# A change to a kernel

A Trainium2 kernel in raw Bass. Each change is traced through the code before it is run; then its result is given, and at the end why.

## The inputs

From the reference program:

~~~python
D_MODEL = 1024
BATCH = 1
SEQ = 256
DEPTH = 1
CHUNK = 64
N_META = 16
BLOCK = math.gcd(N_META, CHUNK)
N_MIXERS = 2
N_LAYERS_A = (DEPTH + N_MIXERS - 1) // N_MIXERS
N_LAYERS_B = DEPTH // N_MIXERS
EPS = 1e-6
D_FF = 2816
A_HEADS = 8
A_DK = D_MODEL // 2 // A_HEADS
A_DV = D_MODEL // A_HEADS
A_CONV = 4
A_QK = A_HEADS * A_DK
A_V = A_HEADS * A_DV
A_COLS = 2 * A_QK + 2 * A_V + 2 * A_HEADS
B_HEADS = 8
B_DK = 128
B_DV = D_MODEL // B_HEADS
B_F = B_HEADS * B_DK
B_I = B_HEADS * B_DV
B_COLS = 2 * B_F + 2 * B_I
DEPTH_2 = 2
HEAD_DIM = 64
N_ATT_HEADS = 8
ATT_WIDTH = N_ATT_HEADS * HEAD_DIM
N_CONV_GROUPS = 8
CONV_WIDTH = 512
MIX_WIDTH = ATT_WIDTH + CONV_WIDTH
IN_COLS = 4 * ATT_WIDTH + 4 * CONV_WIDTH
CONV_K = 3
DILATED_CONFIGS = ((128, 1), (512, 4), (2048, 16))
NUM_BUCKETS = 32
MAX_DISTANCE = 1024
Q_BLOCK = 128
_drawn_inputs = setup_inputs
def setup_inputs(seed=0):
    out = dict(first_inputs(seed))
    for name, value in second_inputs(seed + 1).items():
        if name != "x":
            out[name + "_2"] = value
    return out
def setup_inputs(seed=0):
    import zlib
    import numpy as np
    out = dict(_drawn_inputs(seed))
    spreads = {}
    factors = {'a_conv_b': 3.932, 'rel_bias_2': 3.425, 'post_norm_g_2': 4.11}
    for name, (base, spread) in spreads.items():
        noise = np.random.default_rng([zlib.crc32(name.encode()), seed]).standard_normal(out[name].shape)
        drawn = base * np.exp(spread * noise) if base else spread * noise
        out[name] = __import__('jax').numpy.asarray(drawn.astype(out[name].dtype))
    for name, factor in factors.items():
        out[name] = (out[name] * factor).astype(out[name].dtype)
    return out
~~~

## The kernel

This version passes the check below. Parts that the changes do not touch are left out, as marked.

~~~python
from contextlib import ExitStack
import numpy as np
import concourse.bass as bass
from concourse import mybir
F32 = mybir.dt.float32
F32R = mybir.dt.float32r
ALU = mybir.AluOpType
ACT = mybir.ActivationFunctionType
AX_X = mybir.AxisListType.X
P = 128
D = 1024
KT = D // P
S = 256
NMETA = 16
T = S + NMETA
# ... lines 16 to 18 left out
NH = 8
EPS = 1e-6
NEG = -1.0e30
CH = 1024
# ... lines 23 to 26 left out
NADA = 48
# ... lines 28 to 37 left out
C_ID = 0
# ... lines 39 to 49 left out
def shape_constants():
# ... lines 51 to 59 left out
    mult = (np.abs(rel) <= 64).astype(np.float64) + (rel % 4 == 0) + (rel % 16 == 0)
    lm = np.where(mult > 0, np.log(np.maximum(mult, 1.0)), NEG)
    tab = np.zeros((NH, 512), np.float32)
# ... lines 63 to 66 left out
        self.handle, self.count, self.at = handle, 0, {}
def tick(signal, event):
    signal.count += 1
    signal.at[event] = signal.count
    return signal.handle, 1
class Silent:
    def same(self, *_, **__):
        return self
# ... lines 75 to 81 stand in the diff
            return c.enter_context(nc.sbuf_tensor(name, shape, dt))
        NRAW, NW, NADR = 5, 5, 3
        sb("line_start", [P, 32])
# ... lines 85 to 87 left out
        hT = sb("hT", [P, KT, T])
        u1 = sb("u1", [P, KT, TP], F32R)
        u2 = sb("u2", [P, KT, TP], F32R)
        yg = sb("yg", [P, KT, T])
        sq = sb("sq", [P, 4, T])
        sqa = sb("sqa", [P, 3, T])
        pair = sb("pair", [P, 4, T])
# ... lines 95 to 101 left out
        tmp = sb("tmp", [P, 4, T])
# ... lines 103 to 111 left out
        rst = sb("rst", [P, 4])
# ... lines 113 to 117 left out
        ps = ctx.enter_context(nc.psum_tensor("ps", [P, 8, 512], F32))
        drt = nc.dram_tensor("bias_rows", [NH, 512], F32)
        rows_dr = nc.dram_tensor("weight_rows", [2, 2 * KT, P], F32)
        h1, h2, acc, adr, hf, si = [], [], [], [], [], []
        ax = None
        for n, row in ((T, TP), (S, S)):
# ... lines 124 to 128 left out
            acc.append(sb(f"acc_{n}", [P, 3072], F32, fx))
            adr.append(sb(f"adr_{n}", [P, NADR, CH], F32, fx))
            hf.append(sb(f"hf_{n}", [P, 2, n], F32, fx))
# ... lines 132 to 138 stand in the diff
                cv = sb("cv", [P, 2, T], F32, ax)
                qkA = sb("qk", [P, 8, T], F32, ax)
                vT = sb("vT", [P, 2, T], F32, ax)
                Vs = sb("Vs", [P, 3, NH, 130], F32, ax)
                SW = sb("SW", [P, 4, 640], F32, ax)
                ytm = sb("ytm", [P, 3, 2, P], F32, ax)
                og = sb("og", [P, NH, S], F32, ax)
                g8 = sb("g8", [8, 6, T], F32, ax)
                rows = sb("rows", [8, 3, S], F32, ax)
                nM3 = sb("nM3", [72, S], F32R, ax)
                hi_ = sb("hi_", [8, S], F32R, ax)
                e3 = sb("e3", [72, 8], F32R, ax)
# ... lines 151 to 156 stand in the diff
        sb("side0_shift", [P, 16], F32, fx)
        side = [sb("side0", [P, 4, 2, CH], F32R, fx)]
        fx.close()
        qk2 = []
        qk, Vt, sg, Sb, PT, st_, at_, cu, cw_, m1, m2 = ([] for _ in range(11))
        for l in range(2):
            lx = ExitStack()
# ... lines 164 to 187 left out
        ident = cs[:, C_ID:C_ID + 128]
        ones = cs[:, C_ONE:C_ONE + 128]
        mk = cs[:, C_MASK:C_MASK + 272]
        r0 = tmp[:, 2, :]
        zg = tmp[:, 0:2, :]
        btf = Bt[:, :, :].rearrange("p k t -> p (k t)")
        tb, brow = btf[0:NH, 0:512], btf[0:NH, 512:1024]
        bucket = bucket_of(np.arange(-255, 256))
        steps = [0] + [i for i in range(1, 511) if bucket[i] != bucket[i - 1]] + [512]
        gi, fx_, t1, t2, Fc, on = (g8[:, i, :] for i in range(6))
# ... lines 198 to 204 stand in the diff
        C_F, C_A = (0, 99), 66
        C_QK, C_G, C_V = (169, 209), (177, 217), ((162, 164, 166, 168), (202, 204, 206, 208))
        C_OUT = {"a": (*range(91, 99),), "f1": (*range(143, 162), 163, 165, 167), "l0": (*range(197, 202), 203, 205, 207), "l1": (*range(237, 245),)}
# ... lines 208 to 228 left out
        def half_row(x, t, hf):
            return x[:, 1024 * t + 512 * hf:1024 * t + 512 * hf + 512]
# ... lines 231 to 240 left out
        def signal(name):
            signals.append(Signal(ctx.enter_context(nc.semaphore(name))))
            return signals[-1]
        s_raw = [signal(f"raw_landed{i}") for i in range(NRAW)]
        s_adr = [signal(f"adr_landed{i}") for i in range(NADR)]
        s_x = [signal(f"x_landed{i}") for i in range(4)]
        s_vec, s_cst, s_msk, s_fold = signal("vec_landed"), signal("cst_landed"), signal("msk_landed"), signal("fold_landed")
        s_tab, s_rb, s_brow, s_btile = signal("tab_landed"), signal("rb_landed"), signal("bias_stored"), signal("bias_landed")
        s_rowt = signal("rows_made")
        s_out, s_rows, s_growl, s_g2l = signal("out_stored"), signal("rows_stored"), signal("grow_landed"), signal("g2row_landed")
# ... lines 251 to 257 stand in the diff
        s_sq, s_sqg, s_tanh, s_y1, s_m1 = signal("sq_made"), signal("sqg_made"), signal("tanh_made"), signal("y1_made"), signal("m1_made")
        s_zp, s_qkA, s_gact, s_sw, s_exp, s_osq = signal("zp_copied"), signal("qk_made"), signal("log_gate"), signal("sw_exp"), signal("exp_made"), signal("out_squared")
        s_qk1 = signal("layer_qk1_made")
        s_hsq, s_vrow0 = signal("h_squared"), signal("first_v_rows")
        s_split, s_u2, s_h2, s_y2 = signal("w2_made"), signal("u2_made"), signal("h2_made"), signal("y2_made")
        s_dz, s_wts, s_cact, s_gh, s_first, s_acc, s_part, s_mod = signal("dz_made"), signal("wts_made"), signal("cact_made"), signal("gh_made"), signal("x_squares"), signal("ada_added"), signal("ada_folded"), signal("mod_made")
        s_hy, s_stat, s_scaled, s_hd, s_tmp, s_G = signal("hy_made"), signal("norm_step"), signal("y_scaled"), signal("h_added_dve"), signal("tmp_made"), signal("gains_made")
# ... lines 265 to 267 left out
        s_eps, s_one, s_xacc, s_pow, s_bias, s_accy, s_accg = signal("eps_set"), signal("ones_set"), signal("x_sq_added"), signal("pow_made"), signal("bias_row"), signal("sq_added"), signal("sqg_added")
# ... lines 269 to 272 left out
        def at(s, event):
            return s.at.get(event, 1) if counting[0] else s.at[event]
        def read(key):
            b, k = bank[key]
            return s_bank[b].handle, k
        def reading(key):
            return s_bank[bank[key][0]].handle, 1
        def bank_of(key):
            return bank[key][0]
        def tensor(e):
            rot, spare, uses = [0], [], [0] * 8
            def place(key, b=None):
                if b is None:
                    b = spare.pop() if spare else rot[0] % 4
                    rot[0] += b < 4
                if uses[b]:
                    e.wait_ge(s_bank[b].handle, uses[b])
                uses[b] += 1
                bank[key] = (b, uses[b])
                return b
# ... lines 293 to 298 left out
            def block(key, c, x1, x2, n, mid=None, where=KT - 2):
                e.wait_ge(s_split.handle, c + 1)
                b = place(key)
                for kt in range(KT):
                    if mid and kt == where:
                        mid()
                    m = products(ps[:, b, 0:n], c, kt, x1[:, kt, :], x2[:, kt, :], kt == 0, kt == KT - 1)
                m.then_inc(*tick(s_proj, key))
                last_of[c] = key
            def dense(count, b=4):
                for _ in range(count):
                    e.matmul(ps[:, b, 0:256], dz[:, 0:128], dz[:, :], start=True, stop=True)
# ... lines 311 to 320 stand in the diff
                    e.wait_ge(*high(kt))
                    if last:
                        e.wait_ge(*low(kt))
                        for j, b in enumerate(b_):
                            if c + j == C_A:
                                w = PLACE[c][0][:, o:o + P]
                                e.matmul(ps[:, b, 0:n], w, x1[:, kt, :], start=False, stop=False)
                                m = e.matmul(ps[:, b, 0:n], w, x2[:, kt, :], start=False, stop=True)
                            else:
                                m = products(ps[:, b, 0:n], c + j, kt, x1[:, kt, :], x2[:, kt, :], False, True)
                            m.then_inc(*tick(s_proj, keys[j]))
                            last_of[c + j] = keys[j]
                        break
                    for j, b in enumerate(b_):
                        e.matmul(ps[:, b, 0:n], PLACE[c + j][0][:, o:o + P], x1[:, kt, :], start=i == 0, stop=False)
                        if c + j != C_A:
                            e.matmul(ps[:, b, 0:n], PLACE[c + j][1][:, o:o + P], x1[:, kt, :], start=False, stop=False)
                    e.wait_ge(*low(kt))
                    for j, b in enumerate(b_):
                        e.matmul(ps[:, b, 0:n], PLACE[c + j][0][:, o:o + P], x2[:, kt, :], start=False, stop=False)
                spare.append(7)
# ... lines 342 to 362 left out
            def first_stage():
                x1, x2 = u1[:, :, 0:T], u2[:, :, 0:T]
# ... lines 365 to 369 left out
                for kt in range(KT + 1):
                    if kt < KT:
                        e.wait_ge(s_u1.handle, at(s_u1, ("f0", kt)))
# ... lines 373 to 377 left out
                    if kt:
                        k = kt - 1
                        e.wait_ge(s_u2.handle, at(s_u2, ("f0", k)))
                        m = e.matmul(o, wa[:, k * P:k * P + P], x2[:, k, :], start=False, stop=kt == KT)
                m.then_inc(*tick(s_proj, ("in", 0, 0)))
# ... lines 383 to 392 left out
                m.then_inc(*tick(s_proj, ("in", 0, 1)))
# ... lines 394 to 402 left out
                def x_spread():
                    e.wait_ge(s_pow.handle, at(s_pow, ("r1", "x")))
# ... lines 405 to 409 left out
            def ffn_out(f, s, n):
                t, c = 0, C_F[f] + 2 * NF - 1
                for j in range(KT):
                    key = ("out", s, j)
                    b = place(key)
                    for kt in range(NF):
# ... lines 416 to 426 left out
                        if kt == NF - 1:
                            m.then_inc(*tick(s_proj, key))
                            last_of[c] = key
                        elif t % 8 == 7:
                            m.then_inc(*tick(s_proj, ("chunk", c)))
# ... lines 432 to 438 left out
                column_sums(7, sq[:, 3, :], n, W_FFN, SUM_Y, False, True).then_inc(*tick(s_colsum, ("sum", s)))
                e.wait_ge(s_hy.handle, at(s_hy, (s, "hy", 7)))
# ... lines 441 to 466 stand in the diff
                    m = e.transpose(ps[:, b, 128 * j:128 * j + 128], ygf[:, o:o + 128], ident)
                m.then_inc(*tick(s_utr, ("a", t, hf)))
            def rows_to_features(s, t, hf):
                l = LAYER[s]
                e.wait_ge(*((s_vrow1.handle, at(s_vrow1, (l, t))) if hf else (s_vrow0.handle, at(s_vrow0, (l, t)))))
                b = place(("ut", l, t, hf), bank_of(("tok", s, t, hf)))
# ... lines 473 to 475 left out
                m.then_inc(*tick(s_utr, (l, t, hf)))
            def mlstm():
                x1, x2 = u1[:, :, 0:T], u2[:, :, 0:T]
# ... lines 479 to 553 left out
            def second_stage():
                x1, x2 = u1[:, :, NMETA:T], u2[:, :, NMETA:T]
                def gate_step(b, kt, t, parts):
# ... lines 557 to 559 left out
                    for i in parts:
                        xx, ww = ((x1, a), (x1, bw), (x2, a))[i]
# ... lines 562 to 564 left out
                def gates_of(t, between):
                    b = place(("gtok", t), 5 + t)
                    for k4 in (0, 4):
# ... lines 568 to 575 left out
                        m.then_inc(*tick(s_proj, ("gtok", t, k4)))
# ... lines 577 to 593 left out
                for j in range(GATED):
                    block(("in", 1, 2 * j + 1), C_F[1] + GATED + j, x1, x2, S)
                    if j == 0:
                        gates_back(1)
                        e.wait_ge(s_pow.handle, at(s_pow, ("r2", "a", 1)))
# ... lines 599 to 601 left out
            def attention(l):
                x1, x2 = u1[:, :, NMETA:T], u2[:, :, NMETA:T]
                def scores(k):
                    e.wait_ge(*read(("qk", l, 4 + k)))
                    b_ = [place(("s", l, 2 * k + i), 4 + 3 * i) for i in range(2)]
# ... lines 607 to 630 left out
                def value_step(b, kt, t, parts):
# ... lines 632 to 634 left out
                    for i in parts:
                        xx, ww = ((x1, a), (x1, bw), (x2, a))[i]
# ... lines 637 to 639 left out
                def values_of(t, fill=0):
# ... lines 641 to 649 left out
                    m.then_inc(*tick(s_proj, ("V", l, t)))
# ... lines 651 to 669 left out
            def token_outputs(s, hook=None):
                n = STEPS[s]
                def products_of(i, t):
# ... lines 673 to 683 left out
                    for hf in range(2):
# ... lines 685 to 689 left out
                        e.matmul(out, y, a, start=False, stop=i == n - 1).then_inc(*tick(s_proj, ("tok", s, i, t, hf)))
# ... lines 691 to 693 left out
                for i in range(n):
                    if hook:
                        hook(i)
                    e.wait_ge(s_split.handle, C_OUT[s][i] + 1)
                    products_of(i, 0)
                    if i < early:
# ... lines 700 to 707 stand in the diff
                        h_to_features(0, 1)
                    products_of(i, 1)
                if s in LAYER:
# ... lines 711 to 722 left out
        def scalar(e):
            made = [0]
            def split_to(c):
                while made[0] <= min(c, NCHUNK - 1):
# ... lines 727 to 729 left out
                    if k in BEFORE:
                        e.wait_ge(s_proj.handle, at(s_proj, last_of[BEFORE[k]]))
# ... lines 732 to 735 left out
            def proj(key):
                e.wait_ge(s_proj.handle, at(s_proj, key))
            def out_of(key, n=S):
                return ps[:, bank_of(key), 0:n]
            def first_input():
                e.wait_ge(s_vec.handle, 16)
                e.activation(tmp[:, 0, 0:8], vc[:, V_C:V_C + 8], ACT.Tanh, scale=0.5).then_inc(*tick(s_tanh, "c"))
                split_to(0)
                for k in range(KT):
                    e.wait_ge(s_x[k // 2].handle, 16)
                    e.mul(u1[:, k, 0:T], hT[:, k, :], norm_gain(0, k)).then_inc(*tick(s_u1, ("f0", k)))
                split_to(1)
                for k in range(KT):
# ... lines 749 to 758 left out
                    e.activation(dst, hT[:, k, :], ACT.Square).then_inc(*tick(s_sq, ("x", k)))
# ... lines 760 to 776 left out
            def ffn_out(f, s, n):
                for j in range(KT):
# ... lines 779 to 782 left out
                    if j == 0:
# ... lines 784 to 786 left out
                        e.mul(y, src, gain).then_inc(*reading(key))
                    elif j < KT - 1:
# ... lines 789 to 794 left out
                        e.mul(y, src, gain).then_inc(*reading(key))
                    else:
# ... lines 797 to 799 left out
                        e.mul(y, src, gain).then_inc(*reading(key))
            def rows_of_gains(l):
                e.wait_ge(s_rowt.handle, at(s_rowt, l))
                if l == 0:
                    e.wait_ge(s_u2.handle, at(s_u2, ("a", KT - 1)))
# ... lines 805 to 812 stand in the diff
                        split_to(C_A + NW - 1)
            def mlstm():
# ... lines 815 to 817 left out
                for j in range(8):
# ... lines 819 to 825 left out
                    e.mul(cv[:, i, :], out_of(("qk", j), T), a_tap(3, j)).then_inc(*reading(("qk", j)))
# ... lines 827 to 859 left out
                def sums_over_keys(h):
# ... lines 861 to 863 left out
                    b = bank_of(("num", h))
                    e.mul(ytm[:, h % 3, 0, :], ps[:, b, 0:128], den[:, h % 3, 2:3])
                    m = e.mul(ytm[:, h % 3, 1, :], ps[:, b, 130:258], den[:, h % 3, 3:4])
# ... lines 867 to 872 stand in the diff
                weights(0)
                split_to(c + 18 + NW - 1)
# ... lines 875 to 950 left out
            def squares_of_rows(s, t, hf):
                proj(("tok", s, STEPS[s] - 1, t, hf))
                e.activation(half_row(ygf if s == "a" else hTf, t, hf), ps[:, bank_of(("tok", s, t, hf)), :], ACT.Square,
                             scale=TIMES[s] ** 0.5 / 32, accum_out=sums[:, 2 * t + hf:2 * t + hf + 1]).then_inc(*tick(s_osq, (s, t, hf)))
            def squares_of_h(s, t):
# ... lines 956 to 962 stand in the diff
                                 accum_out=sums[:, 4 + 2 * t + hf:5 + 2 * t + hf]).then_inc(*tick(s_hsq, (s, t, hf)))
            def weighed():
                s, c = "a", C_F[1]
                def upper(t, hf):
                    e.wait_ge(s_utr.handle, at(s_utr, (s, t, hf)))
# ... lines 968 to 971 left out
                def gates(t):
                    proj(("gtok", t, 4))
                    e.wait_ge(s_pow.handle, at(s_pow, ("r2", s, t)))
# ... lines 975 to 994 left out
                for i in range(2):
                    e.wait_ge(s_gtr2.handle, at(s_gtr2, 1))
                    e.copy(gate_cols[:, 512 * i:512 * i + 512], ps[:, bank_of(("gback", i)), :]).then_inc(*reading(("gback", i)))
            def next_input(s):
                l = LAYER[s]
                def rows(t):
                    squares_of_h(s, t)
                    e.wait_ge(s_hg.handle, at(s_hg, (l, t, 0)))
                    e.wait_ge(s_pow.handle, at(s_pow, ("r2", s, t)))
                    e.mul(vrow[:, 0:512], vrow[:, 0:512], rst2[:, t:t + 1]).then_inc(*tick(s_vrow0, (l, t)))
                def upper(t, hf):
                    e.wait_ge(s_utr.handle, at(s_utr, (l, t, hf)))
# ... lines 1007 to 1042 left out
        def vector(e):
# ... lines 1044 to 1053 left out
            def proj(key):
                e.wait_ge(s_proj.handle, at(s_proj, key))
            def out_of(key, n=S):
                return ps[:, bank_of(key), 0:n]
            def ada_step(f):
# ... lines 1059 to 1065 left out
                else:
                    e.wait_ge(s_acc.handle, at(s_acc, k - 3))
                    e.scalar_tensor_tensor(a, w, x, a, ALU.mult, ALU.add).then_inc(*tick(s_acc, k))
            def ada_fold(f, third):
# ... lines 1070 to 1074 left out
                e.tensor_reduce(part[:, 32 * third:32 * third + 32], tr[:, a].rearrange("p (c f) -> p c f", f=32), AX_X,
                                ALU.add).then_inc(*tick(s_part, (f, third)))
# ... lines 1077 to 1085 left out
            def layer_gains(l):
                e.wait_ge(*read(("ada", l)))
                e.scalar_tensor_tensor(G2[:, l, :], mod[:, 24 * l + 8:24 * l + 16], 1.0,
                                       vc[:, V_PRE + 8 * l:V_PRE + 8 * l + 8], ALU.add, ALU.mult).then_inc(*tick(s_G, ("G", l)))
                e.tensor_tensor(GP2[:, l, :], mod[:, 24 * l + 16:24 * l + 24], vc[:, V_POST + 8 * l:V_POST + 8 * l + 8],
                                ALU.mult).then_inc(*tick(s_G, ("GP", l)))
            def first_input():
# ... lines 1093 to 1096 left out
                e.scalar_tensor_tensor(tmp[:, 1, 0:8], tmp[:, 0, 0:8], 1.0, vc[:, V_C:V_C + 8], ALU.add, ALU.mult).then_inc(
                    *tick(s_cact, 0))
                e.wait_ge(s_cact.handle, at(s_cact, 0))
                e.tensor_scalar(cact[:, :], tmp[:, 1, 0:8], 0.5, None, ALU.mult).then_inc(*tick(s_cact, 1))
                e.tensor_scalar(gh[:, :], vc[:, V_NG + 8:V_NG + 16], 0.5, None, ALU.mult).then_inc(*tick(s_gh, 0))
                e.memset(wts[:, :], 1.0 / D).then_inc(*tick(s_wts, "one"))
                e.wait_ge(s_wts.handle, at(s_wts, "one"))
                e.memset(wts[:, 1:2], 2.0 / D).then_inc(*tick(s_wts, "two"))
# ... lines 1105 to 1108 left out
                for k in range(KT):
                    e.wait_ge(s_u1.handle, at(s_u1, ("f0", k)))
                    e.scalar_tensor_tensor(u2[:, k, 0:T], hT[:, k, :], norm_gain(0, k), u1[:, k, 0:T].bitcast(F32), ALU.mult,
                                           ALU.subtract).then_inc(*tick(s_u2, ("f0", k)))
                split_to(2)
                for k in (6, 7):
# ... lines 1115 to 1117 left out
                    e.tensor_tensor(sq[:, k % 4, :], sq[:, (k - 1) % 4, :], sq[:, k % 4, :], ALU.add).then_inc(
# ... lines 1119 to 1122 left out
                e.tensor_scalar(sst[0:16, 2:3], ps[0:16, 7, 256:257], EPS, None, ALU.add).then_inc(*reading(("sum", "x")))
# ... lines 1124 to 1127 left out
                e.wait_ge(s_spread.handle, at(s_spread, ("r1", "x")))
                e.tensor_copy(r0, ps[:, 6, 0:T]).then_inc(*reading(("r1", "x")))
            def ffn_in(f, n):
# ... lines 1131 to 1135 left out
                for j in range(NF):
# ... lines 1137 to 1146 left out
                    if j == (0, GATED)[f]:
                        e.wait_ge(*read(("r1", "x") if f == 0 else ("r2", "a")))
# ... lines 1149 to 1162 left out
            def products_with_h(s, j, n):
# ... lines 1164 to 1175 left out
                e.tensor_tensor(sqa[:, 2, 0:n], sqa[:, 2, 0:n], hyg[:, j % 2, 0:n], ALU.add).then_inc(
# ... lines 1177 to 1213 left out
            def second_scale(s, n):
                tt = sum_tiles(n)
                e.wait_ge(s_pow.handle, at(s_pow, ("r1", s)))
                e.wait_ge(s_colsum.handle, at(s_colsum, ("sumc", s)))
                e.wait_ge(*read(("sum", s)))
                for j, (a, z) in enumerate(tt):
                    m = e.tensor_scalar(msq[0:z - a, j:j + 1], ps[0:z - a, 5, 128 * j:128 * j + 1], rst[0:z - a, j:j + 1],
                                        msq[0:z - a, j:j + 1], ALU.mult, ALU.add)
                m.then_inc(*reading(("sumc", s)))
# ... lines 1223 to 1228 stand in the diff
                else:
                    m.then_inc(*tick(s_scaled, (s, k)))
            def h_added(s, k, n):
                h = hT[:, k, OFF[s]:OFF[s] + n]
                e.wait_ge(s_scaled.handle, at(s_scaled, (s, k)))
                e.tensor_tensor(h, h, yg[:, k, 0:n], ALU.add).then_inc(*tick(s_hd, (s, k)))
            def normalised(s, nxt, n, gain, eps_of):
                first_scale(s, n, eps_of)
                second_scale(s, n)
                def lower(k):
                    e.wait_ge(s_u1.handle, at(s_u1, (nxt, k)))
                    e.tensor_tensor(u2[:, k, 0:n], tmp[:, k % 4, 0:n], u1[:, k, 0:n].bitcast(F32), ALU.subtract).then_inc(
                        *tick(s_u2, (nxt, k)))
                e.wait_ge(s_spread.handle, at(s_spread, ("r1", s)))
# ... lines 1243 to 1266 left out
            def mlstm():
                c = C_A
                split_to(c + NW - 1)
                e.wait_ge(s_spread.handle, at(s_spread, ("r2", "f0")))
# ... lines 1271 to 1273 left out
                e.tensor_scalar(gi, ps[0:8, b, 0:T], vc[0:8, V_GB:V_GB + 1], None, ALU.add).then_inc(*tick(s_gate, "i"))
# ... lines 1275 to 1278 left out
                def log_gates(stage):
                    if stage == 0:
                        e.wait_ge(*read(("gates",)))
                        e.tensor_tensor(gi, gi, t1, ALU.add).then_inc(*tick(s_gate, "i+"))
                        e.scalar_tensor_tensor(fx_, fx_, vc[0:8, V_GB + 1:V_GB + 2], t2, ALU.add, ALU.add).then_inc(
                            *tick(s_gate, "f"))
                    elif stage == 2:
# ... lines 1286 to 1289 left out
                        e.tensor_tensor_scan(Fc, on, t2, 0.0, ALU.mult, ALU.add).then_inc(*tick(s_gate, "F"))
# ... lines 1291 to 1294 left out
                    elif stage == 3:
                        e.wait_ge(s_gate.handle, at(s_gate, "M"))
                        e.tensor_scalar(rows[:, 0, :], t2[:, 16:T], -1.0, None, ALU.mult).then_inc(*tick(s_gate, "-M"))
                        e.tensor_tensor(rows[:, 1, :], Fc[:, 16:T], t2[:, 16:T], ALU.add).then_inc(*tick(s_gate, "m"))
# ... lines 1299 to 1318 left out
                for j in range(8):
# ... lines 1320 to 1323 left out
                    for tap in range(3):
# ... lines 1325 to 1328 left out
                        e.scalar_tensor_tensor(cv[:, i, :], zp[:, i, tap:tap + T], a_tap(tap, j), cv[:, i, :], ALU.mult,
                                               ALU.add).then_inc(*tick(s_cv, (j, tap)))
# ... lines 1331 to 1370 left out
                def output(h):
                    e.wait_ge(s_ytr.handle, at(s_ytr, h))
                    e.scalar_tensor_tensor(og[:, h, :], og[:, h, :], 1.0, ps[:, 6, 0:S], ALU.add, ALU.mult).then_inc(
# ... lines 1374 to 1400 left out
            def weighed():
                s, c = "a", C_F[1]
# ... lines 1403 to 1412 stand in the diff
                                           ALU.add, ALU.add).then_inc(*tick(s_stat, ("h", s, t)))
                    e.wait_ge(s_stat.handle, at(s_stat, ("h", s, t)))
# ... lines 1415 to 1448 left out
            def attention(l):
# ... lines 1450 to 1459 left out
                def scores(k):
# ... lines 1461 to 1463 left out
                    for i in range(2):
# ... lines 1465 to 1469 left out
                        e.scalar_tensor_tensor(Sb[l][:, x, 1, :], ps[:, b, S:2 * S], 0.125, Bt[:, h, 128:384], ALU.mult,
                                               ALU.add).then_inc(*reading(("s", l, h)))
# ... lines 1472 to 1485 left out
                for i in range(20):
# ... lines 1487 to 1501 left out
                    if p_ == 1:
# ... lines 1503 to 1508 left out
                        for tap in (1, 2):
                            e.wait_ge(s_tap.handle, at(s_tap, (l, j, tap - 1)))
                            e.scalar_tensor_tensor(cw_[l][:, 1, :], cu[l][:, tap:S + tap], tap_of(l, tap, j), cw_[l][:, 1, :],
                                                   ALU.mult, ALU.add).then_inc(*tick(s_tap, (l, j, tap)))
# ... lines 1513 to 1530 left out
            def row_scale(s, t):
                e.wait_ge(s_osq.handle, at(s_osq, (s, t, 1)))
                e.scalar_tensor_tensor(sst[:, t:t + 1], sums[:, 2 * t:2 * t + 1], eps0[:, t:t + 1] if s == "f1" else EPS,
                                       sums[:, 2 * t + 1:2 * t + 2], ALU.add, ALU.add).then_inc(*tick(s_stat, ("tok", s, t)))
            def next_input(s):
                l = LAYER[s]
                def rows(t, hf):
                    e.wait_ge(s_pow.handle, at(s_pow, ("r1", s, t)))
                    e.wait_ge(*read(("tok", s, t, hf)))
                    h = half_row(ygf, t, hf)
                    e.scalar_tensor_tensor(h, half_row(hTf, t, hf), rst[:, t:t + 1], h, ALU.mult, ALU.add).then_inc(
                        *tick(s_htok, (s, t, hf)))
                def weighed_h(t, hf):
                    e.wait_ge(s_htok.handle, at(s_htok, (s, t, hf)))
                    e.wait_ge(s_g2l.handle, 16 * G2ROW[l])
                    if t:
                        e.wait_ge(s_utr.handle, at(s_utr, (l, 0, hf)))
# ... lines 1548 to 1590 left out
            def token_outputs():
                split_to(NCHUNK - 1)
                for t in range(2):
# ... lines 1594 to 1596 left out
                    e.wait_ge(s_pow.handle, at(s_pow, ("r1", "l1", t)))
                    for hf in range(2):
                        e.wait_ge(*read(("tok", "l1", t, hf)))
                        y = half_row(hTf, t, hf)
                        e.scalar_tensor_tensor(y, y, rst[:, t:t + 1], half_row(ygf, t, hf), ALU.mult, ALU.add).then_inc(
# ... lines 1602 to 1616 left out
        def gpsimd(e):
            def first_input():
# ... lines 1619 to 1625 left out
                e.tensor_tensor(rst[:, :], sst[:, :], eps3[:, :], ALU.pow).then_inc(*tick(s_one, "rst"))
                for k in range(1, 5):
# ... lines 1628 to 1630 left out
                    e.tensor_tensor(sqa[:, 0, :], sqa[:, 0, :], sq[:, k % 4, :], ALU.add).then_inc(*tick(s_xacc, k))
                e.wait_ge(*read(("sum", "x")))
                e.tensor_tensor(rst[:, 0:3], sst[:, 0:3], eps3[:, 0:3], ALU.pow).then_inc(*tick(s_pow, ("r1", "x")))
# ... lines 1634 to 1640 left out
            def squares(s, n):
                for j in range(1, KT - 1):
# ... lines 1643 to 1645 left out
                    e.tensor_tensor(sqa[:, 0, 0:n], sqa[:, 0, 0:n], sq[:, j % 4, 0:n], ALU.add).then_inc(
# ... lines 1647 to 1650 left out
                    e.tensor_tensor(sqa[:, 1, 0:n], sqa[:, 1, 0:n], sqg[:, j % 2, 0:n], ALU.add).then_inc(
                        *tick(s_accg, (s, j)))
            def first_power(s, n):
                nt = len(sum_tiles(n))
                e.wait_ge(s_stat.handle, at(s_stat, ("sst", s)))
                e.tensor_tensor(rst[:, 0:nt], sst[:, 0:nt], eps3[:, 0:nt], ALU.pow).then_inc(*tick(s_pow, ("r1", s)))
            def second_power(s, n):
                nt = len(sum_tiles(n))
                e.wait_ge(s_stat.handle, at(s_stat, ("max", s)))
                e.tensor_tensor(rst2[:, 0:nt], msh[:, 0:nt], eps3[:, 0:nt], ALU.pow).then_inc(*tick(s_pow, ("r2", s)))
            def h_added(s, n, ks):
                for k in ks:
                    h = hT[:, k, OFF[s]:OFF[s] + n]
                    e.wait_ge(*(read(("r1", s)) if k == KT - 1 else (s_scaled.handle, at(s_scaled, (s, k)))))
                    e.tensor_tensor(h, h, yg[:, k, 0:n], ALU.add).then_inc(*tick(s_hp, (s, k)))
# ... lines 1666 to 1669 left out
            def first_row_scale(s, t):
                e.wait_ge(s_stat.handle, at(s_stat, ("tok", s, t)))
                e.tensor_tensor(rst[:, t:t + 1], sst[:, t:t + 1], eps3[:, t:t + 1], ALU.pow).then_inc(*tick(s_pow, ("r1", s, t)))
# ... lines 1673 to 1703 left out
            squares("f0", T)
            boundary("f0", T)
            e.wait_ge(s_spread.handle, at(s_spread, ("r2", "f0")))
            e.wait_ge(s_zero.handle, 1)
            e.memset(Vs[:, 2, :, :], 0.0).then_inc(*tick(s_pad, "V"))
            e.memset(SW[:, :, 256:368], 0.0)
# ... lines 1710 to 1715 stand in the diff
            next_scales("l0")
            attention(1)
            for t in range(2):
                first_row_scale("l1", t)
        def sync(e):
# ... lines 1721 to 1725 left out
            def rows_stored(l):
                e.wait_ge(*read(("gains", l)))
                e.dma_start(bass.AP(tensor=rows_dr, offset=2 * D * l, ap=[[P, 2 * KT], [1, P]]), row16).then_inc(s_rows.handle, 16)
            def row_load(out, l, i, landed):
                e.wait_ge(s_rows.handle, 16 * (l + 1))
                e.dma_start(out, bass.AP(tensor=rows_dr, offset=2 * D * l + D * i, ap=[[0, P], [1, D]])).then_inc(landed.handle, 16)
            def gain_load(i):
                e.dma_start(grow, nrow[i:i + 1, :].broadcast_to([P, D])).then_inc(s_growl.handle, 16)
            def load(c):
                if c >= NRAW:
                    e.wait_ge(s_split.handle, c - NRAW + 1)
                e.dma_start(raw[:, c % NRAW, :], wst[c]).then_inc(s_raw[c % NRAW].handle, 16)
            def ada_load():
# ... lines 1739 to 1742 left out
                e.dma_start(adr[k // 24][:, k % NADR, :], wada[k]).then_inc(s_adr[k % NADR].handle, 16)
            load(0)
            e.dma_start(vc[:, :], vec).then_inc(s_vec.handle, 16)
            for q in range(4):
                e.dma_start(hT[:, 2 * q:2 * q + 2, :], xT[:, 2 * q:2 * q + 2, :]).then_inc(s_x[q].handle, 16)
            load(1)
            load(2)
            e.dma_start(cs[:, 0:C_MASK], cst[:, 0:C_MASK]).then_inc(s_cst.handle, 16)
            for c in range(3, NCHUNK):
                load(c)
                if c == 6:
                    e.dma_start(cs[:, C_MASK:C_FOLD], cst[:, C_MASK:C_FOLD]).then_inc(s_msk.handle, 16)
                    e.dma_start(cs[:, C_FOLD:NCONST], cst[:, C_FOLD:NCONST]).then_inc(s_fold.handle, 16)
                    e.dma_start(tb, tab).then_inc(s_tab.handle, 16)
                    e.dma_start(rbs[:, :], rb).then_inc(s_rb.handle, 16)
                if c + 1 == 107:
# ... lines 1759 to 1764 stand in the diff
                if c + 1 == 97:
                    row_load(g2row[:, :], 0, 0, s_g2l)
# ... lines 1767 to 1787 left out
            for t in range(2):
                for hf in range(2):
                    e.wait_ge(s_fin.handle, at(s_fin, (t, hf)))
                    e.dma_start(outT[128 * t:128 * t + 128, 512 * hf:512 * hf + 512],
                                hTf[:, 1024 * t + 512 * hf:1024 * t + 512 * hf + 512]).then_inc(s_out.handle, 16)
# ... lines 1793 to 1815 left out
def kernel(x, meta_tokens, norm_gains, ffn_w_in, ffn_w_out, a_w_in, a_conv_w, a_conv_b, a_gate_b, a_w_out,
# ... lines 1817 to 1820 left out
    A = np.asarray
# ... lines 1822 to 1858 left out
    wst = np.ascontiguousarray(np.concatenate(parts, 0))
    wada = np.ascontiguousarray(A(w_ada_2).reshape(2 * KT, P, 3, CH).transpose(0, 2, 1, 3).reshape(NADA, P, CH))
# ... lines 1861 to 1863 left out
    gb = np.zeros((P, 2), np.float32)
    gb[0:8, 0] = A(a_gate_b)[0, 0:8]
    gb[0:8, 1] = A(a_gate_b)[0, 8:16]
    vec = np.concatenate([col(A(norm_gains)[0]), col(A(a_conv_w)[0]), col(a_conv_b), col(b_ada_2),
                          col(pre_norm_g_2), col(post_norm_g_2), col(conv_w_2), col(c_2), gb], 1)
    h = np.concatenate([A(meta_tokens), A(x)[0]], 0)
# ... lines 1870 to 1876 stand in the diff
    build(nc, *aps, out)
    r = run_bass_kernel_spmd(nc, [arrays], core_ids=[0])
    return np.ascontiguousarray(r.results[0]["outT"][None])
~~~

## The check

Each version is built for the chip and then run in the instruction-level simulator with its race detector on. The run must end, and the outputs must be finite and agree with the reference within bounds. A version can fail by a data race, a semaphore race, a deadlock, NaN or inf, wrong values, a read of memory that it has not written, or a refusal by the build. The simulator fills memory that was never written with NaN and refuses most reads of bytes that still belong to an earlier tile.

## Change 1, to the kernel above

~~~diff
--- before.py
+++ after.py
@@ -75,7 +75,7 @@
     matmul = transpose = activation = copy = mul = tensor_tensor = tensor_scalar = same
     scalar_tensor_tensor = tensor_copy = tensor_reduce = tensor_tensor_scan = reciprocal = memset = same
     dma_start = wait_ge = then_inc = same
-def build(nc, xT, wst, wada, vec, cst, tab, rb, nrow, outT):
+def build(nc, xT, wst, wada, vec, cst, tab, rb, nrow, xtok, outT):
     ctx = ExitStack()
     with ctx:
         def sb(name, shape, dt=F32, c=ctx):
@@ -132,7 +132,9 @@
             si.append(sb(f"si_{n}", [P, 2, n], F32, fx))
             fx.close()
             if ax is None:
-                ax = ExitStack()
+                ax, xx = ExitStack(), ExitStack()
+                xt = sb("xt", [P, 2, D], F32, xx)
+                xx.close()
                 y1 = sb("y1", [P, NH, S], F32R, ax)
                 y2 = sb("y2", [P, NH, S], F32R, ax)
                 zp = sb("zp", [P, 2, T + 3], F32, ax)
@@ -151,6 +153,8 @@
                 acol = sb("acol", [P, 3, 8], F32, ax)
                 emc = sb("emc", [P, 2, 8], F32, ax)
                 den = sb("den", [P, 3, 4], F32, ax)
+                sb("line_end_a", [P, 20], F32, ax)
+                ht = sb("ht", [P, 2, D], F32, ax)
                 ax.close()
         fx = ExitStack()
         sb("over_h1_h2", [P, 2 * NF, S], F32, fx)
@@ -198,7 +202,7 @@
         sqg, hyg = pair[:, 0:2, :], pair[:, 2:4, :]
         def flat(x):
             return x[:, :, :].rearrange("p k t -> p (k t)")
-        ygf, hTf, vrow, tmf = flat(yg), flat(hT), flat(pair), flat(tmp)
+        ygf, hTf, vrow, tmf, htf = flat(yg), flat(hT), flat(pair), flat(tmp), flat(ht)
         GATED = 4
         gate_rows, gate_cols = hTf[:, 0:1024], hTf[:, 1024:2048]
         grow = flat(sq)[:, 0:D]
@@ -251,7 +255,8 @@
         s_proj, s_colsum, s_spread, s_ada = signal("proj_done"), signal("colsum_done"), signal("spread_done"), signal("ada_summed")
         s_vtr, s_gtr, s_mask, s_score = signal("v_transposed"), signal("gates_transposed"), signal("mask_spread"), signal("scores_done")
         s_num, s_ytr, s_ptr, s_val = signal("numerators_done"), signal("y_transposed"), signal("p_transposed"), signal("values_done")
-        s_hrow, s_utr = signal("h_rows_done"), signal("u_transposed")
+        s_yrow, s_utr = signal("y_rows_done"), signal("u_transposed")
+        s_xt, s_xy = [signal(f"x_rows_landed{t}") for t in range(2)], signal("y_added_to_x")
         s_hg, s_htok, s_gtok, s_gtr2, s_gcol = signal("h_weighed"), signal("h_by_token"), signal("gates_by_token"), signal("gates_back"), signal("gates_by_feature")
         s_bank = [signal(f"bank{b}_read") for b in range(8)]
         s_upper, s_u1, s_h1, s_si = signal("w1_made"), signal("u1_made"), signal("h1_made"), signal("silu_made")
@@ -311,10 +316,10 @@
             def warm(count):
                 for _ in range(count):
                     e.matmul(ps[:, 4, 0:128], ones, ones, start=True, stop=True)
-            def head(keys, c, x1, x2, n, high, low, fill=6):
+            def head(keys, c, x1, x2, n, high, low, fill=2):
                 e.wait_ge(s_split.handle, c + len(keys))
                 b_ = [place(key) for key in keys]
-                dense(fill)
+                dense(fill, b_[0])
                 for i, kt in enumerate(range(KT)):
                     o = kt * P
                     last = i == KT - 1
@@ -441,26 +446,29 @@
                 place(("sumc", s), 5)
                 column_sums(5, hyg[:, 1, :], n, W_TWO, SUM_Y, True, False)
                 column_sums(5, sqa[:, 2, :], n, W_TWO, SUM_Y, False, True).then_inc(*tick(s_colsum, ("sumc", s)))
+            def rows_of_y(hf):
+                for t in range(2):
+                    place(("yrow", t, hf), (4 + 3 * t) if hf else (rot[0] + 2 + t) % 4)
+                for j in range(4):
+                    k = 4 * hf + j
+                    e.wait_ge(*read(("out", "f0", k)))
+                    for t in range(2):
+                        m = e.transpose(ps[:, bank_of(("yrow", t, hf)), 128 * j:128 * j + 128],
+                                        yg[:, k, 16 + 128 * t:144 + 128 * t], ident)
+                    m.then_inc(*tick(s_yrow, k))
             def both_scales(s, n):
                 e.wait_ge(s_pow.handle, at(s_pow, ("r1", s)))
                 spread(("r1", s), 6, n, rst)
-                dense(6)
+                rows_of_y(0)
                 e.wait_ge(s_pow.handle, at(s_pow, ("r2", s)))
                 spread(("r2", s), 5, n, rst2)
+                rows_of_y(1)
             def rows_of_gains(l):
                 e.wait_ge(s_G.handle, at(s_G, ("GP", l)))
                 b = place(("gains", l), 6 + l)
                 e.transpose(ps[0:2 * KT, b, 0:P], GG[:, l, :], ident).then_inc(*tick(s_rowt, l))
-            def rows_of_h(t):
-                for k in range(KT):
-                    if k % 4 == 0:
-                        b = place(("hrow", t, k // 4), 4 + 2 * t + k // 4)
-                    m = e.transpose(ps[:, b, 128 * (k % 4):128 * (k % 4) + 128], hT[:, k, 16 + 128 * t:144 + 128 * t],
-                                    ident)
-                    if k % 4 == 3:
-                        m.then_inc(*tick(s_hrow, (t, k // 4)))
             def h_to_features(t, hf):
-                e.wait_ge(*read(("hrow", t, hf)))
+                e.wait_ge(s_htok.handle, at(s_htok, ("a", t, hf)))
                 b = place(("uta", t, hf), bank_of(("tok", "a", t, hf)))
                 for j in range(4):
                     o = 1024 * t + 512 * hf + 128 * j
@@ -700,8 +708,6 @@
                         products_of(i, 1)
                     if s == "f1" and i == early:
                         ada_sums(1)
-                    if s == "a" and i in (n - 3, n - 2):
-                        rows_of_h(i - n + 3)
                 for i in range(early, n):
                     if s == "a" and i == n - 1:
                         h_to_features(0, 0)
@@ -805,8 +811,17 @@
                 else:
                     e.wait_ge(s_hsq.handle, at(s_hsq, ("f1", 1, 1)))
                 e.copy(row16, ps[0:2 * KT, 6 + l, 0:P]).then_inc(*reading(("gains", l)))
+            def rows_of_y(hf):
+                e.wait_ge(s_pow.handle, at(s_pow, ("r1", "f0")))
+                e.wait_ge(s_yrow.handle, at(s_yrow, 4 * hf + 3))
+                for t in range(2):
+                    e.mul(half_row(htf, t, hf), ps[:, bank_of(("yrow", t, hf)), :], rst[:, t:t + 1]).then_inc(
+                        *reading(("yrow", t, hf)))
             def normalised(s, n):
+                rows_of_y(0)
                 for k in range(KT):
+                    if k == 3:
+                        rows_of_y(1)
                     e.wait_ge(*(read(("r2", s)) if k == KT - 1 else (s_tmp.handle, at(s_tmp, (s, k)))))
                     e.copy(u1[:, k, 0:n], tmp[:, k % 4, 0:n]).then_inc(*tick(s_u1, ("a", k)))
                     if k == 1:
@@ -867,6 +882,8 @@
                     m.then_inc(*reading(("num", h)))
                 def output(h):
                     e.wait_ge(*read(("y", h)))
+                    if h == 0:
+                        e.wait_ge(s_xy.handle, at(s_xy, (1, 1)))
                     e.copy(y1[:, h, :], og[:, h, :]).then_inc(*tick(s_y1, h))
                 split_to(c + 17 + NW - 1)
                 gate_block(0)
@@ -956,7 +973,7 @@
                 if t == 0 and s != "f1":
                     e.wait_ge(s_rows.handle, 16 if s == "a" else 32)
                 for hf in range(2):
-                    e.wait_ge(*(read(("hrow", t, hf)) if s == "a" else (s_htok.handle, at(s_htok, (s, t, hf)))))
+                    e.wait_ge(s_htok.handle, at(s_htok, (s, t, hf)))
                     if t:
                         e.wait_ge(s_hsq.handle, at(s_hsq, (s, 0, hf)))
                     e.activation(tmf[:, 512 * hf:512 * hf + 512], half_row(ygf, t, hf), ACT.Square, scale=1.0 / 32,
@@ -1223,6 +1240,7 @@
                 e.wait_ge(*read(("sumc", s)))
                 e.tensor_scalar(msh[:, 0:len(tt)], msq[:, 0:len(tt)], EPS, None, ALU.max).then_inc(*tick(s_stat, ("max", s)))
             def scaled(s, k, n):
+                e.wait_ge(s_yrow.handle, at(s_yrow, k))
                 m = e.tensor_tensor(yg[:, k, 0:n], yg[:, k, 0:n], ps[:, 6, 0:n], ALU.mult)
                 if k == KT - 1:
                     m.then_inc(*reading(("r1", s)))
@@ -1403,10 +1421,10 @@
                 def rows(t, hf):
                     e.wait_ge(s_pow.handle, at(s_pow, ("r1", s, t)))
                     e.wait_ge(*read(("tok", s, t, hf)))
-                    e.wait_ge(s_hrow.handle, at(s_hrow, (t, hf)))
+                    e.wait_ge(s_xy.handle, at(s_xy, (t, hf)))
                     h = half_row(ygf, t, hf)
-                    e.scalar_tensor_tensor(h, h, rst[:, t:t + 1], ps[:, bank_of(("hrow", t, hf)), :], ALU.mult,
-                                           ALU.add).then_inc(*reading(("hrow", t, hf)))
+                    e.scalar_tensor_tensor(h, h, rst[:, t:t + 1], half_row(htf, t, hf), ALU.mult, ALU.add).then_inc(
+                        *tick(s_htok, (s, t, hf)))
                 def second_sum(t):
                     e.wait_ge(s_hsq.handle, at(s_hsq, (s, t, 1)))
                     e.scalar_tensor_tensor(msh[:, t:t + 1], sums[:, 4 + 2 * t:5 + 2 * t], EPS, sums[:, 5 + 2 * t:6 + 2 * t],
@@ -1710,6 +1728,12 @@
             e.memset(SW[:, :, 512:640], 0.0).then_inc(*tick(s_pad, "SW"))
             e.wait_ge(s_pad.handle, at(s_pad, "SW"))
             e.memset(Vs[:, :, :, 128:129], 2.0).then_inc(*tick(s_pad, "last"))
+            for t in range(2):
+                e.wait_ge(s_xt[t].handle, 16)
+                for hf in range(2):
+                    e.wait_ge(*read(("yrow", t, hf)))
+                    h = half_row(htf, t, hf)
+                    e.tensor_tensor(h, h, xt[:, t, 512 * hf:512 * hf + 512], ALU.add).then_inc(*tick(s_xy, (t, hf)))
             next_scales("a")
             next_scales("f1")
             attention(0)
@@ -1759,6 +1783,10 @@
                     e.wait_ge(s_proj.handle, at(s_proj, ("tok", "a", KT - 1, 1, 1)))
                 if c + 1 in STORED:
                     rows_stored(STORED[c + 1])
+                if c + 1 in (76, 80):
+                    t = (c + 1 - 76) // 4
+                    e.wait_ge(s_proj.handle, at(s_proj, ("out", "f0", KT - 1)))
+                    e.dma_start(xt[:, t, :], xtok[128 * t:128 * t + 128, :]).then_inc(s_xt[t].handle, 16)
                 if c + 1 == 86:
                     e.wait_ge(s_colsum.handle, at(s_colsum, ("sumc", "f0")))
                     gain_load(0)
@@ -1870,7 +1898,8 @@
     xT = np.ascontiguousarray(h.T.reshape(KT, P, T).transpose(1, 0, 2))
     c, tab = shape_constants()
     arrays = {"xT": xT, "wst": wst, "wada": wada, "vec": np.ascontiguousarray(vec), "cst": c, "tab": tab,
-              "rb": np.ascontiguousarray(A(rel_bias_2).T), "nrow": np.ascontiguousarray(A(norm_gains)[0, 3:6:2])}
+              "rb": np.ascontiguousarray(A(rel_bias_2).T), "nrow": np.ascontiguousarray(A(norm_gains)[0, 3:6:2]),
+              "xtok": np.ascontiguousarray(A(x)[0])}
     nc = bacc.Bacc("TRN2", target_bir_lowering=False, num_devices=1, dynamic_dma_scratch_size=2048)
     aps = [nc.dram_tensor(k, list(v.shape), F32, kind="ExternalInput").ap() for k, v in arrays.items()]
     out = nc.dram_tensor("outT", [S, D], F32, kind="ExternalOutput").ap()
~~~

### Trace

1. The hunks, in order.
   - `build` and the host gain `xtok` = `A(x)[0]`, shape [256, 1024].
   - New buffers: `xt` [128, 2, 1024], opened and closed just before `y1`; `line_end_a`; `ht`, at the end of the `ax` group; and the view `htf`.
   - `s_hrow` becomes `s_yrow`; `s_xt` (two) and `s_xy` are added.
   - `head` fills with `dense(fill, b_[0])` instead of bank 4.
   - Tensor: `rows_of_y` is added in `both_scales`; `rows_of_h` and its two calls go. `h_to_features` waits on `s_htok`.
   - Scalar: `rows_of_y` in `normalised`; `output(0)` waits on `s_xy`; `squares_of_h` waits on `s_htok`.
   - Vector: `scaled` waits on `s_yrow`; `rows` of `weighed` reads `htf`.
   - GpSimd adds `xt` into `htf`. Sync loads `xt` at `c + 1` of 76 and 80.

2. The algebra. Before, the rows of h were transposes of `hT` after f0, that is x + y·r1. Now y is transposed before `scaled`, multiplied by `rst[:, t:t+1]`, and x is added by token. For token rows 16+128t to 143+128t the `xtok` rows are 128t to 128t+127, which agrees because h has 16 meta rows first. f0 is the first stage, so the h before it is x.

3. Does `rst[:, t]` belong to tokens 16+128t onward? `sum_tiles` is left out. The printed `sst[0:16, 2:3]` with `ps[0:16, 7, 256:257]` makes column 2 the 16-row tile. It could be the meta rows or the last 16 tokens; the printed lines allow both. If it were the last 16, the factors would be 16 tokens off. This stays undecided.

4. Banks of `rows_of_y(0)`: `(rot[0] + 2 + t) % 4`. With plain rotation, the last two `out` keys hold banks rot+2 and rot+3; `place` waits for their scalar reads in any case. Half 1 uses banks 4 and 7. Bank 7 held `("sum", s)`, which `second_scale` waits to have been read before `"max"`, and `spread(("r2", s))` stands behind that. Each of the four `place` calls has one scalar `reading` increment, so every count stays in step.

5. Could filler overwrite bank 4 while `yrow` is unread? `head` formerly wrote bank 4 through `dense(6)`. It now writes `b_[0]` after that bank's `place` wait, and the first product there has `start=i == 0`, so the filler's values are dropped. Both are TensorE writes; the Trainium skill's PSUM page says matmuls complete in program order.

6. `s_yrow` ticks for k = 0..7, on TensorE only. k = 0: the transposes wait for `read(("out", "f0", 0))`, so `yg` is written. `scaled` for k = 0 waits for 1, k = 3 for 4, k = 7 for 8, so the in-place scaling follows both transposes of that k. Is there a cycle? `rows_of_y(1)` stands behind r2, which needs `"max"` from `second_scale`; in `normalised` that runs before any `scaled`. The wait graph is open there.

7. Scalar: `rows_of_y(0)` needs r1 and four ticks; half 1, at k == 3, needs eight ticks and free banks. Vector's `scaled` waits only on TensorE ticks, and TensorE's half 1 waits on nothing that scalar does after k == 3. `rst` is rewritten for "a" by GpSimd after its own waits on all four `yrow` reads, so those reads precede it.

8. `xt` is 2·1024·4 = 8192 bytes, the size of `y1` (8·256·4) at the same start. That start may also hold f0's hidden rows. The load waits for `("out", "f0", 7)`; f0's output matmuls complete in order before it. `y1` is first written by `output(0)`, which waits for `at(s_xy, (1, 1))`, the fourth and last GpSimd read of `xt`. That closes the alias.

9. Deadlock through that wait? At c = 79 `load` needs split 75. `split_to(c + 17 + NW - 1)`, with c taken as C_A = 66, reaches 87 before `gate_block(0)`, so the second load can be issued. At c = 75 split 71 is needed, reached by `split_to(C_A + NW - 1)` = 70. GpSimd's pads go out before its new waits, and what follows in its queue is `next_scales("a")`. Each `s_xt` has one DMA and a wait for 16, the full count.

10. Reads of `ht`: scalar writes each half, GpSimd waits for that `yrow` read and adds, and vector waits for `s_xy` (t, hf). Values 1..4 come in program order from one engine. All GpSimd operands are in SBUF; scalar and vector take PSUM legally. GpSimd's order between Q7 cores is not an issue, since each add stays in its partition and waits on scalar.

11. Removed waits: `rows` signalled the bank and now signals `s_htok` with ("a", t, hf); `squares_of_h` and `h_to_features` take that same event. `read(("hrow", ...))` has no printed reader left.

12. What else lies on `ht`? Offsets in `ax`: y1, y2 16384; zp 2200, cv 2176, qk 8704, vT 2176, Vs 12480 bring 44120; SW 10240, ytm 3072, og 8192, g8 6528, rows 3072, nM3 and hi_ 2048, e3 32, acol 96, emc 64, den 48 bring 77512, and the pad 77592, apart from allocator padding. `side0` runs from 45056+64 = 45120 to 77888 if it shares the base. So the first roughly 300 bytes of `ht` may share the tail of `side0`, slot 3, second half.

13. Is that tail written while `ht` is live? `ht` must last until `rows` of "a". The chunks that use `side`, and the entries of `BEFORE`, are left out. `side0` already overlapped `og`, `g8` and `rows`, so its use begins after the mixer's use of those; whether it begins before `rows` is not printed. This is a possible fault, not a shown one.

14. Space: `ht` adds 8 KiB to one arm of a union whose other arms are partly unseen, so the total cannot be formed.

15. Weighing: the printed waits order every new access. The riskiest visible one is `xt` over `y1`, closed by `e.wait_ge(s_xy.handle, at(s_xy, (1, 1)))`. Remaining doubts are the tile order of `rst` and the tail of `side0` over `ht`; both rest on lines not printed. The forecast is a pass, with those two as the reserve.

Verdict before the run: it passes the check (chance of passing: 62 in 100).

### Result

The version passed the check. It also gave the right result on a Trainium2 chip.

## Why change 1 passed

A near version failed with a semaphore race:

~~~text
SemaphoreRace: SP (I-270) increments semaphore 139:x_rows_landed from 16 to 32 and is not ordered after Pool (I-10916)'s wait for it >= 16, which can be met by SP (I-259) (incremented it to 16) and also by this update: on hardware the wait may pass after either.
~~~

From that version to this one:

~~~diff
--- before.py
+++ after.py
@@ -257,5 +257,5 @@
         s_num, s_ytr, s_ptr, s_val = signal("numerators_done"), signal("y_transposed"), signal("p_transposed"), signal("values_done")
         s_yrow, s_utr = signal("y_rows_done"), signal("u_transposed")
-        s_xt, s_xy = signal("x_rows_landed"), signal("y_added_to_x")
+        s_xt, s_xy = [signal(f"x_rows_landed{t}") for t in range(2)], signal("y_added_to_x")
         s_hg, s_htok, s_gtok, s_gtr2, s_gcol = signal("h_weighed"), signal("h_by_token"), signal("gates_by_token"), signal("gates_back"), signal("gates_by_feature")
         s_bank = [signal(f"bank{b}_read") for b in range(8)]
@@ -1730,5 +1730,5 @@
             e.memset(Vs[:, :, :, 128:129], 2.0).then_inc(*tick(s_pad, "last"))
             for t in range(2):
-                e.wait_ge(s_xt.handle, 16 * (t + 1))
+                e.wait_ge(s_xt[t].handle, 16)
                 for hf in range(2):
                     e.wait_ge(*read(("yrow", t, hf)))
@@ -1787,5 +1787,5 @@
                     t = (c + 1 - 76) // 4
                     e.wait_ge(s_proj.handle, at(s_proj, ("out", "f0", KT - 1)))
-                    e.dma_start(xt[:, t, :], xtok[128 * t:128 * t + 128, :]).then_inc(s_xt.handle, 16)
+                    e.dma_start(xt[:, t, :], xtok[128 * t:128 * t + 128, :]).then_inc(s_xt[t].handle, 16)
                 if c + 1 == 86:
                     e.wait_ge(s_colsum.handle, at(s_colsum, ("sumc", "f0")))
~~~

The weakest place is the pair of loads into `xt`. SP issues both `dma_start(xt[:, t, :], ...)` with no printed wait on Pool between them, and Pool takes row block 0 before row block 1. In the near version both loads add 16 to one semaphore, `x_rows_landed`, and Pool waits for `16 * (t + 1)`. The message names the pair: the wait of Pool (I-10916) for >= 16 can be met by SP (I-259), which took it to 16, and also by SP (I-270), which takes it to 32 and is not ordered after that wait; no printed wait orders it after I-259's increment either, which would also have made it safe.

The race is in the message, and the Trainium skill's DMA page gives the chip's reason: engines finish independently, so when two DMAs in flight share a semaphore, increments from the later one can fill the count before the earlier has fully landed. Pool could then add stale `xt` rows.

This version makes `s_xt` a list of two, increments `s_xt[t].handle` and waits with `e.wait_ge(s_xt[t].handle, 16)`. Each semaphore has a single DMA, so 16 means that all of that block has landed.

Another new hazard, `y1` over `xt`, is held by `e.wait_ge(s_xy.handle, at(s_xy, (1, 1)))` before the first `y1` copy.

The trace in hindsight. Step 9 decided the near version's point in one sentence: "Each `s_xt` has one DMA and a wait for 16, the full count." Step 8 closed the alias with `y1`. Step 15 ranked that alias as the riskiest access, while the run of the near version shows a fault at the pair of loads.

Step 3's doubt about the order of `rst` columns is settled by the right result, here and on the chip. Step 13's doubt about `side0` over `ht` rested on left-out lines; no fault was reported there, for this build. Step 12's offsets rest on an assumed common base and no padding, as it says. Step 9 took c as `C_A`, which is printed for vector's `mlstm`; for scalar's the line is left out.

To carry over. Where a change issues two DMAs that can be in flight together and a consumer waits for the first alone, check that each has its own semaphore and that the wait asks for its full 16.
